# A change to a kernel

A Trainium2 kernel in Tile. Each change is traced through the code before it is run; then its result is given, and at the end why.

## The inputs

From the reference program:

~~~python
D_MODEL = 1024
BATCH = 1
SEQ = 256
DEPTH = 2
N_EVEN = (DEPTH + 1) // 2
N_ODD = DEPTH // 2
POOL_WINDOWS = (2, 4, 8, 16)
POOL_GROUPS = len(POOL_WINDOWS)
POOL_GROUP_DIM = D_MODEL // POOL_GROUPS
SSM_EXPAND = 2
SSM_D_INNER = SSM_EXPAND * D_MODEL
SSM_HEAD_DIM = 64
SSM_N_HEADS = SSM_D_INNER // SSM_HEAD_DIM
SSM_N_GROUPS = 8
SSM_HEADS_PER_GROUP = SSM_N_HEADS // SSM_N_GROUPS
SSM_D_STATE = 128
SSM_CONV = 4
SSM_CHUNK = 128
SSM_BC_DIM = SSM_N_GROUPS * SSM_D_STATE
SSM_CONV_DIM = SSM_D_INNER + 2 * SSM_BC_DIM
SSM_IN_DIM = SSM_D_INNER + SSM_CONV_DIM + SSM_N_HEADS
D_FF_DENSE = 2816
N_EXPERTS = 8
TOP_K = 2
D_FF_EXPERT = 3584
NORM_EPS = 1e-6
SSM_NORM_EPS = 1e-5
DT_MIN = 1e-3
DT_MAX = 1e-1
kernel_name = "hybrid_pool_ssd_moe_trunk"
_drawn_inputs = setup_inputs
def setup_inputs(seed: int = 0) -> dict:
    key = jax.random.key(seed)
    ks = jax.random.split(key, 32)
    f32 = jnp.float32
    def nrm(k, shape, fan_in):
        return jax.random.normal(k, shape, f32) * (fan_in ** -0.5)
    def gain(k, shape):
        return 1.0 + 0.1 * jax.random.normal(k, shape, f32)
    dt0 = jnp.exp(jax.random.uniform(ks[14], (N_ODD, SSM_N_HEADS), f32)
                  * (np.log(DT_MAX) - np.log(DT_MIN)) + np.log(DT_MIN))
    dt_bias = dt0 + jnp.log(-jnp.expm1(-dt0))
    return {
        "x": jax.random.normal(ks[0], (BATCH, SEQ, D_MODEL), f32),
        "pool_norm_w": gain(ks[1], (N_EVEN, D_MODEL)),
        "pool_w": nrm(ks[2], (N_EVEN, POOL_GROUPS, POOL_GROUP_DIM, POOL_GROUP_DIM), POOL_GROUP_DIM),
        "pool_scale": 0.5 + 0.05 * jax.random.normal(ks[3], (N_EVEN, D_MODEL), f32),
        "dense_norm_w": gain(ks[4], (N_EVEN, D_MODEL)),
        "dense_w_gate": nrm(ks[5], (N_EVEN, D_MODEL, D_FF_DENSE), D_MODEL),
        "dense_w_up": nrm(ks[6], (N_EVEN, D_MODEL, D_FF_DENSE), D_MODEL),
        "dense_w_down": nrm(ks[7], (N_EVEN, D_FF_DENSE, D_MODEL), D_FF_DENSE),
        "ssd_norm_w": gain(ks[8], (N_ODD, D_MODEL)),
        "ssd_w_in": nrm(ks[9], (N_ODD, D_MODEL, SSM_IN_DIM), D_MODEL),
        "ssd_conv_w": 0.5 * jax.random.normal(ks[10], (N_ODD, SSM_CONV, SSM_CONV_DIM), f32),
        "ssd_conv_b": 0.02 * jax.random.normal(ks[11], (N_ODD, SSM_CONV_DIM), f32),
        "ssd_dt_bias": dt_bias,
        "ssd_a_log": jnp.log(jax.random.uniform(ks[12], (N_ODD, SSM_N_HEADS), f32, 1.0, 16.0)),
        "ssd_d": gain(ks[13], (N_ODD, SSM_N_HEADS)),
        "ssd_gate_norm_w": gain(ks[15], (N_ODD, SSM_D_INNER)),
        "ssd_w_out": nrm(ks[16], (N_ODD, SSM_D_INNER, D_MODEL), SSM_D_INNER),
        "moe_norm_w": gain(ks[17], (N_ODD, D_MODEL)),
        "moe_w_router": nrm(ks[18], (N_ODD, D_MODEL, N_EXPERTS), D_MODEL),
        "moe_w_gate": nrm(ks[19], (N_ODD, N_EXPERTS, D_MODEL, D_FF_EXPERT), D_MODEL),
        "moe_w_up": nrm(ks[20], (N_ODD, N_EXPERTS, D_MODEL, D_FF_EXPERT), D_MODEL),
        "moe_w_down": nrm(ks[21], (N_ODD, N_EXPERTS, D_FF_EXPERT, D_MODEL), D_FF_EXPERT),
        "final_norm_w": gain(ks[22], (D_MODEL,)),
    }
def setup_inputs(seed=0):
    import zlib
    import numpy as np
    out = dict(_drawn_inputs(seed))
    spreads = {}
    factors = {}
    for name, (base, spread) in spreads.items():
        noise = np.random.default_rng([zlib.crc32(name.encode()), seed]).standard_normal(out[name].shape)
        drawn = base * np.exp(spread * noise) if base else spread * noise
        out[name] = __import__('jax').numpy.asarray(drawn.astype(out[name].dtype))
    for name, factor in factors.items():
        out[name] = (out[name] * factor).astype(out[name].dtype)
    return out
~~~

## The kernel

This version passes the check below. Parts that the changes do not touch are left out, as marked.

~~~python
from contextlib import ExitStack
import concourse.bass as bass
import concourse.tile as tile
from concourse import mybir
from concourse._compat import with_exitstack
F32 = mybir.dt.float32
F32R = mybir.dt.float32r
BF16 = mybir.dt.bfloat16
I32 = mybir.dt.int32
AF = mybir.ActivationFunctionType
ALU = mybir.AluOpType
AX = mybir.AxisListType
P = 128
D = 1024
T = 256
WINDOWS = (2, 4, 8, 16)
NFD = 11
NPAIR = 4
NE = 8
NFB = 7
NEG = -1e30
C_PN, C_GN, C_CB, C_CW, C_DTB, C_AL, C_MN, C_RT = 0, 8, 24, 56, 184, 185, 186, 194
C_ID = 258
C_IOTA, C_INV, C_TRI8 = C_ID + 128, C_ID + 256, C_ID + 260
NCOL = C_ID + 324
B_ID, B_NEG, B_TRI, B_ONE, B_SEL = 0, 128, 256, 384, 512
NBF = 544
NU = 17
NQ = 9
NQA = 15
NU2 = 5
NHT = 2
HALF = P // 2
NWARM = 12
NWARM2 = 3
class Stream:
    def __init__(self, nc, unit, chunks):
        self.nc, self.chunks = nc, chunks
        self.pools, self.of, self.cur, self.total, self.clock = [], {}, [], 0, 0
        self.add_pool(unit, NU)
        self.nd = self.ns = self.nu = 0
        self.raw, self.parts = {}, {}
        self.used = self.live = self.reserve = 0
        self.look, self.hold = 2, 1
    def add_pool(self, pool, n):
        self.pools.append((pool, [0] * n))
        self.total += n
    def get(self, shape, dt=F32):
        self.used += 1
        assert self.used <= self.total, "units"
        pool, times = min((p for p in self.pools if p[1]), key=lambda p: p[1][0])
        times.pop(0)
        t = pool.tile(shape, dt, tag="u", name="u")
        self.of[id(t)] = (t, times)
        return t
    def put(self, *tiles):
        for t in tiles:
            self.clock += 1
            self.of.pop(id(t))[1].append(self.clock)
            self.used -= 1
    def pump(self, to=1 << 30):
        while self.nd < min(len(self.chunks), to):
            if self.total - self.used <= max(0, self.look + self.hold - self.live) + 1 + self.reserve:
                break
            src, scale = self.chunks[self.nd]
            t = self.get([P, src.shape[-1]])
            self.nc.sync.dma_start(t, src)
            self.raw[self.nd] = t
            self.nd += 1
    def ahead(self, to):
        while self.ns < min(to, len(self.chunks)):
            i = self.ns
            src, scale = self.chunks[i]
            n = src.shape[-1]
            if i not in self.raw:
# ... lines 76 to 78 left out
            if i == 0:
                for h in range(2):
                    c = slice(h * D, (h + 1) * D)
                    self.nc.scalar.activation(hi[:, c], raw[:, c], AF.Copy)
                    if h == 0:
                        self.nc.vector.tensor_sub(lo[:, c], raw[:, c], hi.bitcast(F32)[:, c])
                self.rest = lambda: (self.nc.vector.tensor_sub(lo[:, D:], raw[:, D:], hi.bitcast(F32)[:, D:]),
                                     self.put(raw))
            elif scale is None:
                self.nc.scalar.activation(hi, raw, AF.Copy)
                self.nc.vector.tensor_sub(lo, raw, hi.bitcast(F32))
            else:
                for p, s in enumerate(range(0, n, D)):
                    c, w = slice(s, s + D), scale[p]
                    self.nc.scalar.activation(hi[:, c], raw[:, c], AF.Copy, scale=w)
                    self.nc.vector.scalar_tensor_tensor(lo[:, c], raw[:, c], w, hi.bitcast(F32)[:, c],
                                                        op0=ALU.mult, op1=ALU.subtract)
# ... lines 96 to 100 left out
            self.pump()
    def next(self, k, look=None):
        self.ahead(self.nu + 1 + (self.look if look is None else look))
        hi, lo = self.parts.pop(self.nu)
        self.cur.append((hi, lo))
        self.nu += 1
        return (hi.rearrange("p (k f) -> p k f", k=k), lo.rearrange("p (k f) -> p k f", k=k))
    def done(self, n=1):
        for _ in range(n):
            self.put(*self.cur.pop(0))
        self.live -= n
        self.pump()
@with_exitstack
def trunk_kernel(ctx, tc, x, cols, bands, cbf, rows, dskip, poolw, dgate, dup, ddown, wdt, wxbc, wz, wout,
                 mgate, mup, mdown, out, stop=None):
    nc = tc.nc
    cst = ctx.enter_context(tc.tile_pool(name="cst", bufs=1))
    unit = ctx.enter_context(tc.tile_pool(name="unit", bufs=NU))
    qp = ctx.enter_context(tc.tile_pool(name="qp", bufs=NQ))
    sm = ctx.enter_context(tc.tile_pool(name="sm", bufs=1))
    psA = ctx.enter_context(tc.tile_pool(name="psA", bufs=4, space=bass.MemoryType.PSUM))
    psB = ctx.enter_context(tc.tile_pool(name="psB", bufs=4, space=bass.MemoryType.PSUM))
    ctx.enter_context(tc.manual_schedule())
    mm, act, dve, pool = nc.tensor.matmul, nc.scalar.activation, nc.vector, nc.gpsimd
    def pa(shape=(P, 512), dt=F32):
        return psA.tile(list(shape), dt, tag="a", name="a")
    one_tag = []
    def pb(shape=(P, 512), dt=F32):
        if one_tag:
            return pa(shape, dt)
        return psB.tile(list(shape), dt, tag="b", name="b")
    def q(shape=(P, 512), dt=F32):
        return qp.tile(list(shape), dt, tag="q", name="q")
    small_n = [0]
    def small(shape, dt=F32, bufs=1):
        small_n[0] += 1
        return sm.tile(list(shape), dt, name=f"s{small_n[0]}")
    xs = cst.tile([P, 2, D], F32, name="xs")
    col = cst.tile([P, NCOL], F32, name="col")
    cb = cst.tile([P, NBF], BF16, name="cb")
    rowp = ctx.enter_context(tc.tile_pool(name="rowp", bufs=1))
    def row(i, eng=None, pool=None):
        t = (pool or rowp).tile([P, D], F32, tag="row", name="row")
        (eng or nc.scalar).dma_start(t, bass.AP(tensor=rows.tensor, offset=rows.offset + i * D,
                                                ap=[[0, P], [1, D]]))
        return t
    core_scope = ctx.enter_context(ExitStack())
    padp = core_scope.enter_context(tc.tile_pool(name="padp", bufs=1))
    qap = core_scope.enter_context(tc.tile_pool(name="qap", bufs=NQA))
    def qa(shape=(P, 512), dt=F32):
        return qap.tile(list(shape), dt, tag="qa", name="qa")
# ... lines 152 to 154 left out
    dsk = cst.tile([P, 32], F32, name="dsk")
    chunks = [(poolw, None)]
    order = []
    for f in range(NFD):
# ... lines 159 to 162 left out
    for j in range(NPAIR):
        bc, xx = [wxbc[8 + j], wxbc[12 + j]], [wxbc[2 * j], wxbc[2 * j + 1]]
        order += [wz[0], wz[1], wdt] + bc + xx if j == 0 else [wz[2 * j]] + bc + [wz[2 * j + 1]] + xx
    chunks += [(a, None) for a in order]
    for o in range(8):
        chunks.append((wout[o], [col[:, C_GN + 2 * o + e:C_GN + 2 * o + e + 1] for e in range(2)]))
    nbs = NE * NFB
    def gu(src, b):
        return [(src[b // NFB, b % NFB, h], None) for h in range(2)]
    chunks += gu(mgate, 0) + gu(mup, 0)
    for b in range(nbs):
        if b + 1 < nbs:
            chunks += gu(mgate, b + 1) + gu(mup, b + 1)
        chunks += gu(mdown, b)
    chunks[-12:] = chunks[-12:-10] + chunks[-8:-4] + chunks[-10:-8] + chunks[-4:]
    end = chunks.pop()[0]
    chunks += [(end[:, :D], None), (end[:, D:], None)]
    st = Stream(nc, unit, chunks)
    U, free = st.get, st.put
    ident = col[:, C_ID:C_ID + P]
    iota1 = col[:, C_IOTA:C_IOTA + P]
    eps6 = cst.tile([P, 1], F32, name="eps6")
    eps5 = cst.tile([P, 1], F32, name="eps5")
    dve.memset(eps6, 1e-6)
    dve.memset(eps5, 1e-5)
    def table(f):
        act(small([P, 1]), eps6, f)
    def mean_square(src, junk, parts, h, on_act=True):
        c = slice(h * 512, (h + 1) * 512)
        if on_act:
            act(junk[:, c], src[:, c], AF.Square, accum_out=parts[:, h:h + 1])
        else:
            dve.scalar_tensor_tensor(junk[:, c], src[:, c], 1.0, src[:, c], op0=ALU.mult, op1=ALU.mult,
                                     accum_out=parts[:, h:h + 1])
    def rstd(parts):
        s1, rs = small([P, 1]), small([P, 1])
        dve.tensor_add(s1, parts[:, 0:1], parts[:, 1:2])
        act(s1, s1, AF.Sqrt, scale=1.0 / D, bias=eps6)
        dve.reciprocal(rs, s1)
        return rs
    def hilo(hi, lo, src):
        act(hi, src, AF.Copy)
        dve.tensor_sub(lo, src, hi.bitcast(F32))
    def norm(t, w, junk, add):
        parts = small([P, 2])
        for h in range(2):
            add(t, h)
            mean_square(xs[:, t], junk, parts, h)
        rs = rstd(parts)
        for h in range(2):
            c = slice(h * 512, (h + 1) * 512)
            dve.scalar_tensor_tensor(junk[:, c], xs[:, t, c], rs, w[:, c], op0=ALU.mult, op1=ALU.mult)
    def norm_T(t, junk, th, tl):
        for kk in range(2):
            ps = pb((P, 4, P))
            for k in range(4):
                nc.tensor.transpose(ps[:, k], junk[:, (4 * kk + k) * P:(4 * kk + k + 1) * P], ident)
            d = (slice(None), slice(4 * kk, 4 * kk + 4), slice(t * P, (t + 1) * P))
            hilo(th[d], tl[d], ps)
    def wst(ps, wh, wl, f, xh, xl, ks):
        n = len(ks)
        c = slice(f * P, (f + 1) * P)
        for i, k in enumerate(ks):
            mm(ps, wh[:, k, c], xh[:, k], start=i == 0, stop=False)
            mm(ps, wh[:, k, c], xl[:, k], start=False, stop=False)
        for i, k in enumerate(ks):
            mm(ps, wl[:, k, c], xh[:, k], start=False, stop=i == n - 1)
    between = []
    def rows_mm(acc, tiles, start, stop, by_half=False):
        n = len(tiles)
        ops = []
        for i, (lh, ll, wh, wl) in enumerate(tiles):
            ops += [(lh, wh, start and i == 0, False), (ll, wh, False, False)]
        for i, (lh, ll, wh, wl) in enumerate(tiles):
            ops.append((lh, wl, False, stop and i == n - 1))
        for hs in ((0,), (1,)) if by_half else ((0, 1),):
            for a, w, first, last in ops:
                for h in hs:
# ... lines 241 to 243 left out
    def finish(src):
        for t in range(2):
            nc.sync.dma_start(out.rearrange("(t p) d -> p t d", p=P)[:, t], src[:, t])
    st.look = 4
# ... lines 248 to 269 left out
    def half(t, h):
        c = slice(h * 512, (h + 1) * 512)
        act(hh[:, t, c], xs[:, t, c], AF.Copy, scale=rs2[t])
        return lambda: dve.scalar_tensor_tensor(hl[:, t, c], xs[:, t, c], rs2[t], hh.bitcast(F32)[:, t, c],
                                                op0=ALU.mult, op1=ALU.subtract)
    def root(t):
        dve.tensor_add(sums[t], parts2[t][:, 0:1], parts2[t][:, 1:2])
        act(sums[t], sums[t], AF.Sqrt, scale=1.0 / D, bias=eps6)
# ... lines 278 to 295 left out
    for t in range(2):
        for g in range(4):
            for c in range(2):
                ch = slice((2 * g + c) * P, (2 * g + c + 1) * P)
                o = pps[g][c][:, t * P:]
                b = band[:, g, 256:384] if t else band[:, g, :256]
                mm(o, hh[:, t, ch], b, start=t == 0, stop=False)
                mm(o, hl[:, t, ch], b, start=False, stop=t == 1)
    pTs = []
    for g in range(4):
        ph, pl = q((P, 2, T), F32R), q((P, 2, T), F32R)
        for c in range(2):
            w = col[:, C_PN + 2 * g + c:C_PN + 2 * g + c + 1]
            act(ph[:, c], pps[g][c], AF.Copy, scale=w)
            dve.scalar_tensor_tensor(pl[:, c], pps[g][c], w, ph.bitcast(F32)[:, c], op0=ALU.mult, op1=ALU.subtract)
        pTs.append((ph, pl))
    st.rest()
    free(bandu, band, hh, hl)
    pwh, pwl = st.next(8, 0)
    th, tl = U([P, 8, T], F32R), U([P, 8, T], F32R)
    acc = [[pa(), pa()] for t in range(2)]
    for i in range(NWARM2):
        mm(acc[0][0], warm[:, :P], warm[:, 512:], start=True, stop=True)
    def pool_y(t):
        for g in range(4):
            o = acc[t][g // 2][:, (g % 2) * 256:(g % 2) * 256 + 256]
            ph, pl = pTs[g]
            for c in range(2):
                l = slice(t * P, (t + 1) * P)
                mm(o, ph[:, c, l], pwh[:, 2 * g + c], start=c == 0, stop=False)
                mm(o, ph[:, c, l], pwl[:, 2 * g + c], start=False, stop=False)
                mm(o, pl[:, c, l], pwh[:, 2 * g + c], start=False, stop=c == 1)
    def add_pool(t, h):
        s = slice(h * 512, (h + 1) * 512)
        y = qa()
        if t:
            dve.tensor_mul(y, acc[t][h], w_scale[:, s])
        else:
            for i in range(2):
                g = slice(i * 256, i * 256 + 256)
                dve.scalar_tensor_tensor(y[:, g], acc[t][h][:, g], col[:, C_INV + 2 * h + i:C_INV + 2 * h + i + 1],
                                         w_scale[:, h * 512 + i * 256:h * 512 + i * 256 + 256],
                                         op0=ALU.mult, op1=ALU.mult)
        dve.tensor_add(xs[:, t, s], xs[:, t, s], y)
    def add_acc(t, h):
        s = slice(h * 512, (h + 1) * 512)
        dve.tensor_add(xs[:, t, s], xs[:, t, s], acc[t][h])
# ... lines 343 to 354 left out
    def first_block(t):
        l = slice(t * P, (t + 1) * P)
        ps = pb((P, 2, 256))
        for i, (wh, wl) in enumerate(first):
            for k in range(8):
                a, b = th[:, k, l], tl[:, k, l]
                mm(ps[:, i], a, wh[:, k], start=k == 0, stop=False)
                mm(ps[:, i], a, wl[:, k], start=False, stop=False)
                mm(ps[:, i], b, wh[:, k], start=False, stop=k == 7)
        return ps
    def first_act(ps):
        sil = q((P, 256))
        act(sil, ps[:, 0], AF.Silu)
        dve.tensor_mul(sil, sil, ps[:, 1])
        return sil
    st.ahead(3)
    norm(1, w_dense, xn[:, 1], add_pool)
    table(AF.Silu)
    first = [st.next(8, 0), st.next(8, 0)]
    f0 = first_block(0)
    norm_T(1, xn[:, 1], th, tl)
# ... lines 376 to 380 left out
    acc = [[pa(), pa()] for t in range(2)]
    def down(f, parts, w=None, ts=(0, 1)):
        dh, dl = w or st.next(2)
        for t in ts:
            l = slice(t * P, (t + 1) * P)
            rows_mm(acc[t], [(parts[0][:, c, l], parts[1][:, c, l], dh[:, c], dl[:, c]) for c in range(2)],
                    f == 0, f == NFD - 1, f == NFD - 1)
        if w is None:
            st.done()
    parts = []
    st.look = 2
    for f in range(NFD):
# ... lines 393 to 397 left out
        if f:
            gps = pb((P, 2, T))
            wh, wl = st.next(8)
            for c in range(2):
                wst(gps[:, c], wh, wl, c, th, tl, range(8))
            st.done()
            sil = q((P, 2, T))
            act(sil, gps, AF.Silu)
            ups = pb((P, 2, T))
            wh, wl = st.next(8)
            for c in range(2):
                wst(ups[:, c], wh, wl, c, th, tl, range(8))
            st.done()
            if f == 1:
# ... lines 412 to 424 left out
    st.reserve = 2
    last = [st.next(2, 2), st.next(2, 1)]
    for i in range(2):
        down(NFD - 2 + i, parts[NFD - 2 + i], last[i], (0,))
# ... lines 429 to 437 left out
    norm_T(0, xn[:, 0], thz, tlz)
    st.ahead(st.nu + 2)
    down(NFD - 1, parts[NFD - 1], last[1], (1,))
    st.done(2)
    norm(1, w_ssd, xn[:, 1], add_acc)
    st.reserve, st.look = 2, 2
    th, tl = thz, tlz
    nega = cst.tile([P, 1], F32, name="nega")
    nc.scalar.dma_start(dsk, bass.AP(tensor=dskip.tensor, offset=dskip.offset, ap=[[0, P], [1, 32]]))
    acs3 = padp.tile([96, T], BF16, name="acs3")
    tmaj = padp.tile([P, 2, P], F32, name="tmaj")
    def dt_part():
        wh, wl = st.next(8)
        dps = pb((P, T))
        wst(dps, wh, wl, 0, th, tl, range(8))
        st.done()
        act(nega, col[:, C_AL:C_AL + 1], AF.Exp)
# ... lines 455 to 461 left out
        kc = small([P, 8])
        for i, k in enumerate(odd):
            pool.memset(kc[:, i:i + 1], 1.0 / k)
        pool.tensor_scalar(r, e, 2.0, None, op0=ALU.add)
# ... lines 466 to 503 left out
        ps = pa((P, 2, P))
        for c in range(2):
            nc.tensor.transpose(ps[:, c], stk[:, c * P:(c + 1) * P], ident)
        act(tmaj, ps, AF.Copy)
        yield
    def hb(what, c, j):
        o = what * 32 + 8 * j
        return tmaj[:, c, o:o + 8, None].to_broadcast([P, 8, 64])
    pads = [padp.tile([P, 2, T + 4], F32, name=f"pad{i}") for i in range(2)]
# ... lines 513 to 515 left out
    def xbc_chunk(ct0):
        wh, wl = st.next(8)
        ps = pb((P, 2, T))
        for c in range(2):
            wst(ps[:, c], wh, wl, c, th, tl, range(8))
        st.done()
        pad = pads[npad[0] % 2]
        npad[0] += 1
        act(pad[:, :, 4:], ps, AF.Copy)
        r = q((P, 2, T))
        w = [[col[:, C_CW + 4 * (ct0 + c) + k:C_CW + 4 * (ct0 + c) + k + 1] for k in range(4)] for c in range(2)]
# ... lines 527 to 533 left out
        return r
    def z_tile(zps, t, i, wh, wl):
        l = slice(t * P, (t + 1) * P)
        for k in range(4):
            mm(zps[t], th[:, 4 * i + k, l], wh[:, k], start=i == 0 and k == 0, stop=False)
            mm(zps[t], tl[:, 4 * i + k, l], wh[:, k], start=False, stop=False)
        for k in range(4):
            mm(zps[t], th[:, 4 * i + k, l], wl[:, k], start=False, stop=i == 1 and k == 3)
    def z_chunk(zps, i):
        wh, wl = st.next(4)
        for t in range(2):
            z_tile(zps, t, i, wh, wl)
        st.done()
    yT = {}
    ssq = cst.tile([P, 2, NPAIR], F32, name="ssq")
    def core(j, B, C, X, sz):
# ... lines 550 to 552 left out
        bt = qa((P, 2, P))
        act(bt, bps, AF.Copy)
        xt = []
        def x_tokens(c):
            ps = pa((P, 2, 2, P))
            for i in range(2):
                for s in range(2):
                    nc.tensor.transpose(ps[:, i, s], X[i][:, s, c * P:(c + 1) * P], ident)
            xt.append(qa((P, 8, 64)))
            act(xt[c].rearrange("p h d -> p (h d)"), ps.rearrange("p i s d -> p (i s d)"), AF.Copy)
        x_tokens(0)
        yield
# ... lines 565 to 579 left out
        W = {}
# ... lines 581 to 599 left out
        S = qa((P, 2, 256))
        act(S, sps, AF.Copy)
        def diag(c):
            yps = pa((P, 8, 64))
            for h in range(8):
                mm(yps[:, h], W[h // 4, c][:, h % 4], xdt[c][:, h], start=True, stop=True)
            return yps
        def gated(c, eng):
            yf = xd[c].rearrange("p h d -> p (h d)")
            eng.tensor_mul(yf, yf, sz[c])
            return lambda: act(sz[c], yf, AF.Square, accum_out=ssq[:, c, j:j + 1])
# ... lines 611 to 626 left out
        if j % 2 == 0:
            yT[j // 2] = (U([P, 8, T], F32R), U([P, 8, T], F32R))
        yh, yl = yT[j // 2]
        for t in range(2):
            ps = pa((P, 4, P))
            for k in range(4):
                nc.tensor.transpose(ps[:, k], xd[t].rearrange("p h d -> p (h d)")[:, k * P:(k + 1) * P], ident)
            d = (slice(None), slice(4 * (j % 2), 4 * (j % 2) + 4), slice(t * P, (t + 1) * P))
            hilo(yh[d], yl[d], ps)
        square()
    cores = {}
    def step(*js):
        for j in js:
            if j in cores:
                next(cores[j], None)
    for j in range(NPAIR):
        zps = [pb(), pb()]
        if j == 0:
            zw = [st.next(4, 1), st.next(4, 0)]
            for i in range(2):
                z_tile(zps, 0, i, *zw[i])
# ... lines 648 to 653 left out
            dtg = dt_part()
            next(dtg)
        else:
            z_chunk(zps, 0)
            if j == 1:
                next(dtg)
            step(j - 2)
        B = xbc_chunk(16 + 2 * j)
        if j == 0:
            next(dtg)
        step(j - 2, j - 1)
        C = xbc_chunk(24 + 2 * j)
        if j == 1:
            next(dtg)
        step(j - 1)
        if j:
# ... lines 670 to 676 left out
        X = []
        for i in range(2):
            X.append(xbc_chunk(4 * j + 2 * i))
            act(X[i], X[i], AF.Silu)
            if j == 0:
                next(dtg)
            step(j - 1)
        cores[j] = core(j, B, C, X, sz)
# ... lines 685 to 688 left out
    def add_out(t, h):
        s = slice(h * 512, (h + 1) * 512)
        dve.scalar_tensor_tensor(xs[:, t, s], acc[t][h], rgr[:, t:t + 1], xs[:, t, s], op0=ALU.mult, op1=ALU.add)
    def route_x(t, h):
        s = slice(h * 512, (h + 1) * 512)
        xw = q()
        pool.tensor_mul(xw, xs[:, t, s], w_moe[:, s])
        act(hnh[:, t, s], xw, AF.Copy)
        return lambda eng: eng.tensor_sub(hnl[:, t, s], xw, hnh.bitcast(F32)[:, t, s])
    def route_T(t):
        xT = [q((P, 4, P)), q((P, 4, P))]
        for kk in range(2):
            ps = pa((P, 4, P))
            for k in range(4):
                nc.tensor.transpose(ps[:, k], xs[:, t, (4 * kk + k) * P:(4 * kk + k + 1) * P], ident)
            (act(xT[kk], ps, AF.Copy) if kk else dve.tensor_copy(xT[kk], ps))
        return xT
    def route_l(t, xT):
        lps = pa((P, 8))
        def part(k):
            return lambda: mm(lps, xT[k // 4][:, k % 4], rtw[:, k], start=k == 0, stop=k == 7)
        return lps, [part(k) for k in range(8)]
    def out_proj(o, w=None, ts=(0, 1), by_half=False):
        wh, wl = w or st.next(2)
        yh, yl = yT[o // 4]
        k = [(2 * o + e) % 8 for e in range(2)]
        for t in ts:
            l = slice(t * P, (t + 1) * P)
            rows_mm(acc[t], [(yh[:, k[e], l], yl[:, k[e], l], wh[:, e], wl[:, e]) for e in range(2)],
                    o == 0, o == 7, by_half)
        if w is None:
            st.done()
# ... lines 721 to 724 left out
    def choose(t):
        other = lg[:, t, None, :].to_broadcast([P, 8, 8])
        own = lg[:, t, :, None].to_broadcast([P, 8, 8])
        dve.tensor_tensor(cgt[:, t], other, own, op=ALU.is_gt)
        dve.tensor_tensor(ceq[:, t], other, own, op=ALU.is_equal)
        dve.tensor_mul(ceq[:, t], ceq[:, t], tri8)
        dve.tensor_add(cgt[:, t], cgt[:, t], ceq[:, t])
        dve.tensor_reduce(rank[:, t], cgt[:, t], axis=AX.X, op=ALU.add)
        dve.tensor_scalar(selb[:, t], rank[:, t], 1.5, None, op0=ALU.is_lt)
    st.reserve, st.look = 2, 2
    acc = [[pb(), pb()] for t in range(2)]
    for o in range(6):
        out_proj(o)
        step(*([NPAIR - 2, NPAIR - 1] if o < 2 else [NPAIR - 1]))
        if o == 3:
            free(*yT[0])
    step(NPAIR - 1)
    core_scope.close()
    unit2 = ctx.enter_context(tc.tile_pool(name="unit2", bufs=NU2))
    htp = ctx.enter_context(tc.tile_pool(name="htp", bufs=NHT))
    st.add_pool(unit2, NU2)
    def U2(shape, dt=F32):
        return unit2.tile(shape, dt, tag="u", name="u")
# ... lines 748 to 751 left out
    dve.reciprocal(rgr, rg)
    last = [st.next(2, 2), st.next(2, 1)]
    hnh, hnl = U([P, 2, D], F32R), U([P, 2, D], F32R)
    for i in range(2):
# ... lines 756 to 774 left out
    st.hold = 2
# ... lines 776 to 785 left out
    def keep_warm(n):
        for i in range(n):
            mm(wps, cb[:, B_ID:B_ID + P], cb[:, :512], start=True, stop=True)
# ... lines 789 to 802 left out
    pos1 = cst.tile([P, 2, 8], F32, name="pos1")
    dve.tensor_mul(pos1, pps, sel)
    nh, pos_o, pos_e = small([P, 8]), cst.tile([P, 2, 8], F32, name="pos_o"), cst.tile([P, 2, 8], F32, name="pos_e")
# ... lines 806 to 809 left out
    few = cst.tile([P, 8], F32, name="few")
    dve.tensor_scalar(few, cps, HALF + 0.5, None, op0=ALU.is_lt)
    many = cst.tile([P, 8], I32, name="many")
    dve.tensor_scalar(many, cps, HALF + 0.5, None, op0=ALU.is_gt)
    shift = cst.tile([P, P], F32R, name="shift")
    pool.memset(shift.bitcast(F32)[:, HALF:], 0.0)
    pool.tensor_copy(shift[:, :HALF], ident[:, HALF:])
    comb = cst.tile([P, 2, 8, 2], F32, name="comb")
    flag = cst.tile([P, 1], I32, name="flag")
    def combine():
        top, den, ex = small([P, 2]), small([P, 2]), small([P, 2, 8])
        for t in range(2):
            dve.tensor_scalar(lg[:, t], lg[:, t], rs2[t], None, op0=ALU.mult)
            pool.tensor_copy(comb[:, t, :, 1], rs2[t].to_broadcast([P, 8]))
        dve.tensor_reduce(top, lg, axis=AX.X, op=ALU.max)
        dve.tensor_sub(ex, lg, top[:, :, None].to_broadcast([P, 2, 8]))
        act(ex, ex, AF.Exp)
        dve.tensor_mul(ex, ex, sel)
        dve.tensor_reduce(den, ex, axis=AX.X, op=ALU.add)
        dve.reciprocal(den, den)
        dve.tensor_mul(comb[:, :, :, 0], ex, den[:, :, None].to_broadcast([P, 2, 8]))
        cmx = small([P, 1])
        dve.tensor_reduce(cmx, cps, axis=AX.X, op=ALU.max)
        dve.tensor_scalar(flag, cmx, 128.5, None, op0=ALU.is_gt)
# ... lines 834 to 836 left out
    def gather(e0, pos, alloc=U):
        pr = Pair()
        pr.D = q((P, 2, 2, P), F32R)
        Dp = pr.D.rearrange("p t e (s a) -> p t e s a", a=2)
        for a in range(2):
            dve.tensor_tensor(Dp[:, :, :, :, a], iota1[:, None, None, :HALF].to_broadcast([P, 2, 2, HALF]),
                              pos[a][:, :, e0:e0 + 2, None].to_broadcast([P, 2, 2, HALF]), op=ALU.is_equal)
        pr.x = [alloc([P, 8, 2, P], F32R) for e in range(2)]
        Dv = pr.D.rearrange("p t e s -> p t (e s)")
        if e0 == 0 and pos[2] is pos1:
            keep_warm(3)
        yield pr
        for kk in range(4):
            ph, pl = pa((P, 2, T)), pb((P, 2, T))
            for src, ps in ((hnh, ph), (hnl, pl)):
                for k in range(2):
                    c = slice((2 * kk + k) * P, (2 * kk + k + 1) * P)
                    for t in range(2):
                        mm(ps[:, k], src[:, t, c], Dv[:, t], start=t == 0, stop=t == 1)
            for e in range(2):
                s = slice(e * P, (e + 1) * P)
                act(pr.x[e][:, 2 * kk:2 * kk + 2, 0], ph[:, :, s], AF.Copy)
            for e in range(2):
                s = slice(e * P, (e + 1) * P)
                dve.tensor_copy(pr.x[e][:, 2 * kk:2 * kk + 2, 1], pl[:, :, s])
            if kk == 0:
                plain = q((P, 2, 2, P))
                dve.tensor_tensor(plain, iota1[:, None, None, :].to_broadcast([P, 2, 2, P]),
                                  pos[2][:, :, e0:e0 + 2, None].to_broadcast([P, 2, 2, P]), op=ALU.is_equal)
            yield pr
        ps = pb((P, 2, 2))
        for e in range(2):
            for i, one_hot in enumerate((pr.D.bitcast(F32), plain)):
                for t in range(2):
                    mm(ps[:, e, i:i + 1], one_hot[:, t, e], comb[:, t, e0 + e, i:i + 1], start=t == 0, stop=t == 1)
        pr.g = small([P, 2, 2])
        dve.tensor_copy(pr.g, ps)
        yield pr
    def transposed_slots(pr, e, dt=None):
        ps = pb((P, 2, P))
        for t in range(2):
            nc.tensor.transpose(ps[:, t], pr.D.bitcast(F32)[:, t, e], ident)
        dt = dt or sm.tile([P, 2, P], F32R, tag="dt", name="dt", bufs=2)
        act(dt, ps, AF.Copy)
        return dt
    def scatter_part(dt, yh, yl, t, h):
        ps = pa() if h else pb()
        mm(ps, dt[:, t], yh[h], start=True, stop=False)
        mm(ps, dt[:, t], yl[h], start=False, stop=True)
        s = slice(h * 512, (h + 1) * 512)
        dve.tensor_add(xs[:, t, s], xs[:, t, s], ps)
    def scatter(dt, yh, yl):
        for t in range(2):
            for h in range(2):
                scatter_part(dt, yh, yl, t, h)
    def gate_out(acc, g, y=None):
        y = y or [q(dt=F32R) for _ in range(4)]
        yh, yl = y[:2], y[2:]
        for h in range(2):
            act(yh[h], acc[h], AF.Copy, scale=g)
            dve.scalar_tensor_tensor(yl[h], acc[h], g, yh[h].bitcast(F32), op0=ALU.mult, op1=ALU.subtract)
        return yh, yl
    todo = []
    def either(e, large, small):
        ready = todo[:]
        todo.clear()
        def products(ops):
            for o in ops:
                mm(*o[:3], start=o[3], stop=o[4], skip_group_check=True)
        def fold(m, low, ps):
            mm(ps, m, low, start=False, stop=True, skip_group_check=True)
        with tc.If(many_r[e] > 0) as branch:
            n = len(large) - 4
            products(large[:n])
            for f, m, low, ps, _ in ready:
                if f != e:
                    fold(m, low, ps)
            products(large[n:])
        with branch.Else():
            n = len(small) - 4
            products(small[:n])
            for f, m, low, ps, _ in ready:
                fold(m, low, ps)
            products(small[n:])
        for t in ready:
            t[-1]()
    shifts = {}
    def later(e, ps, then):
        low = q(dt=F32R)
        act(low, ps, AF.Copy)
        todo.append((e, shifts.get(e, shift), low, ps, then))
    def gmm(ps, b):
        e = b // NFB
        x = pair[e // 2].x[e % 2]
        large, small = [], []
        for i, (wh, wl) in enumerate([st.next(4) for i in range(2)]):
            ends = [], []
            for k in range(4):
                kk, first, last = 4 * i + k, i == 0 and k == 0, i == 1 and k == 3
                both = x[:, kk].rearrange("p a s -> p (a s)")[:, ::2]
                large += [(ps, x[:, kk, 0], wh[:, k], first, False), (ps, x[:, kk, 1], wh[:, k], False, False)]
                ends[0].append((ps, x[:, kk, 0], wl[:, k], False, last))
                small.append((ps, both, wh[:, k], first, False))
                ends[1].append((ps, both, wl[:, k], False, last))
            large += ends[0]
            small += ends[1]
        if b == 1:
            either(e, large[:12], small[:8])
            either(e, large[12:], small[8:])
        else:
            either(e, large, small)
        st.done(2)
    pair = {}
    pr = None
    gen = gather(0, (pos_e, pos_o, pos1))
    for _ in range(5):
        pair[0] = next(gen)
    many_r = []
    def load_flag():
        e = len(many_r)
        many_r.append(nc.values_load(many[0:1, e:e + 1], engines=(mybir.EngineType.PE,), min_val=0, max_val=1,
                                     skip_runtime_bounds_check_because="a comparison's result"))
    load_flag()
    st.ahead(st.nu + 2)
    def gate(b):
        ps, sil, e = pa(), q(), b // NFB
        gmm(ps, b)
        def then():
            if b == 0:
                next(gen)
            act(sil, ps, AF.Silu, scale=pair[e // 2].g[:, e % 2, 1:2])
            if b == nbs - 1:
                table(AF.Sqrt)
        later(e, ps, then)
        return sil
    def up(b, sil):
        ps, e = pa(), b // NFB
        gmm(ps, b)
        later(e, ps, lambda: dve.scalar_tensor_tensor(sil, ps, pair[e // 2].g[:, e % 2, 1:2], sil,
                                                      op0=ALU.mult, op1=ALU.mult))
        return sil
    def Tr(h):
        ps = pb((P, 4, P))
        for k in range(4):
            nc.tensor.transpose(ps[:, k], h[:, k * P:(k + 1) * P], ident)
        hx = htp.tile([P, 4, P, 2], F32R, tag="ht", name="ht")
        hilo(hx[:, :, :, 0], hx[:, :, :, 1], ps)
        return hx
    def down_part(b, acc, hx, tiles):
        first, last = b % NFB == 0, b % NFB == NFB - 1
        large, small = [], []
        for ks, (dh, dl) in zip(tiles, [st.next(len(ks)) for ks in tiles]):
            ends = [], []
            for i, k in enumerate(ks):
                both = hx[:, k].rearrange("p s a -> p (s a)")[:, :P]
                for h in range(2):
                    c = slice(h * 512, (h + 1) * 512)
                    s, z = first and k == 0, last and k == 3
                    large.append((acc[h], hx[:, k, :, 0], dh[:, i, c], s, False))
                    small.append((acc[h], both, dh[:, i, c], s, False))
                    ends[0].append((acc[h], hx[:, k, :, 0], dl[:, i, c], False, z))
                    ends[1].append((acc[h], both, dl[:, i, c], False, z))
                for h in range(2):
                    large.append((acc[h], hx[:, k, :, 1], dh[:, i, slice(h * 512, (h + 1) * 512)], False, False))
            large += ends[0]
            small += ends[1]
        if len(tiles) == 1 and len(tiles[0]) == 1:
            large.sort(key=lambda o: o[0] is acc[1])
            small.sort(key=lambda o: o[0] is acc[1])
        either(b // NFB, large, small)
        st.done(len(tiles))
    both = ((0, 1), (2, 3))
    st.reserve = 0
    sil = gate(0)
    combine()
    h = up(0, sil)
    pend = gen = acc = None
    for b in range(nbs - 3):
        e, fb = b // NFB, b % NFB
        if e % 2 == 0 and fb == NFB - 4 and e + 2 < NE:
            st.reserve = 2
        if fb == NFB - 2 and e + 1 < NE:
            shifts[e + 1] = q((P, P), F32R)
            act(shifts[e + 1], shift, AF.Copy, scale=few[:, e + 1:e + 2])
        if fb == 2 and e + 1 < NE:
            load_flag()
        if b == 4:
            more = nc.values_load(flag[0:1, 0:1], min_val=0, max_val=1,
                                  skip_runtime_bounds_check_because="a comparison's result")
        sil = gate(b + 1)
        hx = Tr(h)
        if pend is not None:
            scatter(*pend)
            pend = None
        if e % 2 == 1 and fb == 0 and e + 1 < NE:
            gen = gather(e + 1, (pos_e, pos_o, pos1))
            st.reserve = 0
        if gen is not None:
            pair[e // 2 + 1] = next(gen)
            if fb == NFB - 2:
                gen = None
        h = up(b + 1, sil)
        if (b + 1) % NFB == NFB - 1:
            free(pair[e // 2].x[e % 2])
        if fb == 0:
            acc = [pb(), pb()]
            shifts.clear()
        pr = pair[e // 2]
        if fb == NFB - 1:
            dt = transposed_slots(pr, e % 2)
        down_part(b, acc, hx, both)
        if fb == NFB - 1:
            pend = (dt,) + gate_out(acc, pr.g[:, e % 2, 0:1])
    hT = []
    sil = gate(nbs - 2)
    hT.append(Tr(h))
    h = up(nbs - 2, sil)
    sil = gate(nbs - 1)
    h2 = up(nbs - 1, sil)
    hT.append(Tr(h))
    free(pr.x[1])
    dt = transposed_slots(pr, 1)
    down_part(nbs - 3, acc, hT[0], both)
    down_part(nbs - 2, acc, hT[1], both[:1])
    hT.append(Tr(h2))
    down_part(nbs - 2, acc, hT[1], both[1:])
    down_part(nbs - 1, acc, hT[2], both[:1])
    for k in both[1]:
        down_part(nbs - 1, acc, hT[2], ((k,),))
    assert st.nu == len(chunks)
    y = [U([P, 2, 512], F32R) for h in range(2)]
    scatter(dt, *gate_out(acc, pr.g[:, 1, 0:1], [y[h][:, i] for i in range(2) for h in range(2)]))
    one_tag.append(1)
    with tc.If(more > 0):
        pos2 = [small([P, 2, 8]) for a in range(3)]
        dve.tensor_scalar(pos2[2], pos1, -128.0, None, op0=ALU.add)
        dve.tensor_scalar(pos2[1], pos2[2], 0.5, None, op0=ALU.mult)
        dve.tensor_scalar(pos2[0], pos2[1], 0.5, None, op0=ALU.add)
        for e in range(NE):
            if e % 2 == 0:
                for pr2 in gather(e, pos2, U2):
                    pass
            acc2 = [pa(), pa()]
            for fb in range(NFB):
                pss = []
                for src in (mgate, mup):
                    ps = pa()
                    for i in range(2):
                        w = U2([P, 4, 512])
                        nc.sync.dma_start(w.rearrange("p k f -> p (k f)"), src[e, fb, i])
                        for k in range(4):
                            kk = 4 * i + k
                            mm(ps, pr2.x[e % 2].bitcast(F32)[:, kk, 0], w[:, k], start=kk == 0, stop=False)
                            mm(ps, pr2.x[e % 2].bitcast(F32)[:, kk, 1], w[:, k], start=False, stop=kk == 7)
                    pss.append(ps)
                h, g = q(), pr2.g[:, e % 2, 1:2]
                act(h, pss[0], AF.Silu, scale=g)
                dve.scalar_tensor_tensor(h, pss[1], g, h, op0=ALU.mult, op1=ALU.mult)
                ps = pb((P, 4, P))
                for k in range(4):
                    nc.tensor.transpose(ps[:, k], h[:, k * P:(k + 1) * P], ident)
                hT = q((P, 4, P))
                act(hT, ps, AF.Copy)
                for i in range(2):
                    w = U2([P, 2, D])
                    nc.sync.dma_start(w.rearrange("p k f -> p (k f)"), mdown[e, fb, i])
                    for k in range(2):
                        kk = 2 * i + k
                        for hf in range(2):
                            mm(acc2[hf], hT[:, kk], w[:, k, hf * 512:(hf + 1) * 512],
                               start=fb == 0 and kk == 0, stop=fb == NFB - 1 and kk == 3)
            dt2 = transposed_slots(pr2, e % 2, q((P, 2, P), F32R))
            scatter(dt2, *gate_out(acc2, pr2.g[:, e % 2, 0:1]))
    one_tag.clear()
    table(AF.Sqrt)
    ov = out.rearrange("(t p) d -> p t d", p=P)
    o = U([P, 2, D])
    jk = U([P, 2, D])
    sq = [small([P, 2]) for t in range(2)]
    def final(t, h):
        mean_square(xs[:, t], jk[:, t], sq[t], h)
        if t:
            s = slice(h * 512, (h + 1) * 512)
            pool.tensor_mul(o[:, 1, s], xs[:, 1, s], w_fin[:, s])
    sums, rs = [small([P, 1]) for t in range(2)], [small([P, 1]) for t in range(2)]
    def root(t):
        dve.tensor_add(sums[t], sq[t][:, 0:1], sq[t][:, 1:2])
        act(sums[t], sums[t], AF.Sqrt, scale=1.0 / D, bias=eps6)
    final(0, 0)
    final(0, 1)
    final(1, 0)
    root(0)
    final(1, 1)
    dve.reciprocal(rs[0], sums[0])
    for h in range(2):
        s = slice(h * 512, (h + 1) * 512)
        dve.scalar_tensor_tensor(o[:, 0, s], xs[:, 0, s], rs[0], w_fin[:, s], op0=ALU.mult, op1=ALU.mult)
        nc.sync.dma_start(ov[:, 0, s], o[:, 0, s])
        if h == 0:
            root(1)
            dve.reciprocal(rs[1], sums[1])
    for h in range(2):
        s = slice(h * 512, (h + 1) * 512)
        act(o[:, 1, s], o[:, 1, s], AF.Copy, scale=rs[1])
        nc.sync.dma_start(ov[:, 1, s], o[:, 1, s])
def _columns(v, n):
    return v.reshape(n, P).T
def layout(np, inputs):
    f32 = np.float32
    a = {k: np.asarray(v) for k, v in inputs.items()}
    r = {}
    r["x"] = a["x"].reshape(T, D)
    inv = np.ones((P, 4), f32)
    band = np.zeros((P, 4, 272), f32)
    tt = np.arange(P)[:, None]
    for g, w in enumerate(WINDOWS):
        to = np.arange(T)[None, :]
        cnt = np.minimum(to + 1, w)
        full = (to >= w - 1)
        m = ((tt <= to) & (tt > to - w)).astype(f32) - np.where(tt == to, cnt, 0)
        band[:, g, :144] = np.where(full, m / w, m)[:, :144]
        m = ((tt <= tt.T) & (tt > tt.T - w)).astype(f32) - np.where(tt == tt.T, w, 0)
        band[:, g, 144:] = m / w
        for i in range(w - 1):
            inv[i, g] = f32(1.0) / f32(i + 1)
    ident = np.eye(P, dtype=f32)
    iota1 = np.broadcast_to(np.arange(1, P + 1, dtype=f32), (P, P))
    tri8 = np.broadcast_to((np.arange(8)[None, :] < np.arange(8)[:, None]).astype(f32).reshape(1, 64), (P, 64))
    four = lambda v: np.concatenate([v.reshape(32, 1)] * 4, axis=0)
    r["cols"] = np.concatenate([
        _columns(a["pool_norm_w"], 8), _columns(a["ssd_gate_norm_w"], 16), _columns(a["ssd_conv_b"], 32),
        a["ssd_conv_w"].reshape(4, 32, P).transpose(2, 1, 0).reshape(P, 128),
        four(a["ssd_dt_bias"]), four(a["ssd_a_log"]),
        _columns(a["moe_norm_w"], 8),
        a["moe_w_router"].reshape(8, P, 8).transpose(1, 0, 2).reshape(P, 64),
        ident, iota1, inv, tri8], axis=1)
    bf = mybir.dt.np(BF16) if hasattr(mybir.dt, "np") else None
    if bf is None:
        import ml_dtypes
        bf = ml_dtypes.bfloat16
    negm = np.where(np.arange(P)[:, None] > np.arange(P)[None, :], f32(NEG), f32(0))
    tri = (np.arange(P)[:, None] <= np.arange(P)[None, :]).astype(f32)
    sel = (np.arange(P)[:, None] % 32 == np.arange(32)[None, :]).astype(f32)
    r["bands"] = band.reshape(P, 1088).astype(bf)
    r["cbf"] = np.concatenate([ident, negm, tri, np.ones((P, P), f32), sel], axis=1).astype(bf)
    r["rows"] = np.concatenate([a[k].reshape(1, D) for k in
                                ("pool_scale", "dense_norm_w", "ssd_norm_w", "moe_norm_w", "final_norm_w")], axis=0)
    r["dskip"] = a["ssd_d"].reshape(32)
    r["poolw"] = a["pool_w"].reshape(8, P, 256).transpose(1, 0, 2).reshape(P, 2048)
    def kf(w, n):
        return w.reshape(8, P, n, 256).transpose(2, 1, 0, 3).reshape(n, P, 2048)
    def kd(w, n):
        return w.reshape(n, 2, P, D).transpose(0, 2, 1, 3).reshape(n, P, 2048)
    r["dgate"] = kf(a["dense_w_gate"], NFD)
    r["dup"] = kf(a["dense_w_up"], NFD)
    r["ddown"] = kd(a["dense_w_down"], NFD)
    w_in = a["ssd_w_in"].reshape(D, 6176)
    w4 = w_in[:, 6144:]
    r["wdt"] = np.concatenate([w4] * 4, axis=1).reshape(8, P, P).transpose(1, 0, 2).reshape(P, 1024)
    r["wxbc"] = kf(w_in[:, 2048:6144], 16)
    r["wz"] = w_in[:, :2048].reshape(2, 4, P, 4, 512).transpose(3, 0, 2, 1, 4).reshape(8, P, 2048)
    r["wout"] = kd(a["ssd_w_out"], 8)
    for k, n in (("mgate", "moe_w_gate"), ("mup", "moe_w_up")):
        r[k] = a[n].reshape(NE, 2, 4, P, NFB, 512).transpose(0, 4, 1, 3, 2, 5).reshape(NE, NFB, 2, P, 2048)
    r["mdown"] = a["moe_w_down"].reshape(NE, NFB, 2, 2, P, D).transpose(0, 1, 2, 4, 3, 5).reshape(NE, NFB, 2, P, 2048)
    return r
_INS = ["x", "cols", "bands", "cbf", "rows", "dskip", "poolw", "dgate", "dup", "ddown", "wdt", "wxbc", "wz", "wout",
        "mgate", "mup", "mdown"]
def kernel(**inputs):
    import numpy as np
    import concourse.bacc as bacc
# ... lines 1208 to 1211 left out
    for name in _INS:
        v = np.ascontiguousarray(arrays[name])
        feed[f"in_{name}"] = v
        args.append(nc.dram_tensor(f"in_{name}", v.shape, mybir.dt.from_np(v.dtype), kind="ExternalInput").ap())
    args.append(nc.dram_tensor("out_0", (T, D), F32, kind="ExternalOutput").ap())
# ... lines 1217 to 1221 left out
~~~

## The check

Each version is built for the chip and then run in the instruction-level simulator with its race detector on. The run must end, and the outputs must be finite and agree with the reference within bounds. A version can fail by a data race, a semaphore race, a deadlock, NaN or inf, wrong values, a read of memory that it has not written, or a refusal by the build. The simulator fills memory that was never written with NaN and refuses most reads of bytes that still belong to an earlier tile. Tile gives a tile its slot at its first write; tiles of one tag take their slots in the order in which the code first writes them, while other ready work may be reordered; a deadlock over slots is found when the kernel is built. The race detector takes semaphore waits and drains, with what follows from them, as order. Queue order serves between TensorE's matmuls and transposes, except in the row-tile case below; on another engine it does not order a compute instruction's write after an earlier compute instruction's read, whatever the distance. It also counts as data races, when nothing orders them, two engines on one PSUM bank and 32-partition quadrant, reads included; two matmuls from different row tiles of one tiling mode into one bank and quadrant; and two Pool instructions in which different Q7 cores both read or both write the same 16 partitions, the cores being counted from each operand's start partition. A wait on an engine's compute instruction covers its earlier compute instructions. Most reads of SBUF or PSUM bytes last written under another tensor's name are refused, padding included.

## Change 1, to the kernel above

~~~diff
--- before.py
+++ after.py
@@ -929,7 +929,13 @@
         e = b // NFB
         x = pair[e // 2].x[e % 2]
         large, small = [], []
-        for i, (wh, wl) in enumerate([st.next(4) for i in range(2)]):
+        halves = [st.next(4) for i in range(1 if b == 1 else 2)]
+        for i in range(2):
+            if i == len(halves):
+                either(e, large, small)
+                large, small = [], []
+                halves.append(st.next(4))
+            wh, wl = halves[i]
             ends = [], []
             for k in range(4):
                 kk, first, last = 4 * i + k, i == 0 and k == 0, i == 1 and k == 3
@@ -940,17 +946,15 @@
                 ends[1].append((ps, both, wl[:, k], False, last))
             large += ends[0]
             small += ends[1]
-        if b == 1:
-            either(e, large[:12], small[:8])
-            either(e, large[12:], small[8:])
-        else:
-            either(e, large, small)
+        either(e, large, small)
         st.done(2)
     pair = {}
     pr = None
     gen = gather(0, (pos_e, pos_o, pos1))
-    for _ in range(5):
-        pair[0] = next(gen)
+    pair[0] = next(gen)
+    combine()
+    for _ in range(4):
+        next(gen)
     many_r = []
     def load_flag():
         e = len(many_r)
@@ -962,8 +966,6 @@
         ps, sil, e = pa(), q(), b // NFB
         gmm(ps, b)
         def then():
-            if b == 0:
-                next(gen)
             act(sil, ps, AF.Silu, scale=pair[e // 2].g[:, e % 2, 1:2])
             if b == nbs - 1:
                 table(AF.Sqrt)
@@ -1008,7 +1010,7 @@
     both = ((0, 1), (2, 3))
     st.reserve = 0
     sil = gate(0)
-    combine()
+    next(gen)
     h = up(0, sil)
     pend = gen = acc = None
     for b in range(nbs - 3):
@@ -1064,8 +1066,6 @@
     for k in both[1]:
         down_part(nbs - 1, acc, hT[2], ((k,),))
     assert st.nu == len(chunks)
-    y = [U([P, 2, 512], F32R) for h in range(2)]
-    scatter(dt, *gate_out(acc, pr.g[:, 1, 0:1], [y[h][:, i] for i in range(2) for h in range(2)]))
     one_tag.append(1)
     with tc.If(more > 0):
         pos2 = [small([P, 2, 8]) for a in range(3)]
@@ -1095,25 +1095,28 @@
                 ps = pb((P, 4, P))
                 for k in range(4):
                     nc.tensor.transpose(ps[:, k], h[:, k * P:(k + 1) * P], ident)
-                hT = q((P, 4, P))
-                act(hT, ps, AF.Copy)
+                hT2 = q((P, 4, P))
+                act(hT2, ps, AF.Copy)
                 for i in range(2):
                     w = U2([P, 2, D])
                     nc.sync.dma_start(w.rearrange("p k f -> p (k f)"), mdown[e, fb, i])
                     for k in range(2):
                         kk = 2 * i + k
                         for hf in range(2):
-                            mm(acc2[hf], hT[:, kk], w[:, k, hf * 512:(hf + 1) * 512],
+                            mm(acc2[hf], hT2[:, kk], w[:, k, hf * 512:(hf + 1) * 512],
                                start=fb == 0 and kk == 0, stop=fb == NFB - 1 and kk == 3)
             dt2 = transposed_slots(pr2, e % 2, q((P, 2, P), F32R))
             scatter(dt2, *gate_out(acc2, pr2.g[:, e % 2, 0:1]))
     one_tag.clear()
     table(AF.Sqrt)
+    y = [U([P, 2, 512], F32R) for h in range(2)]
+    yh, yl = gate_out(acc, pr.g[:, 1, 0:1], [y[h][:, i] for i in range(2) for h in range(2)])
     ov = out.rearrange("(t p) d -> p t d", p=P)
     o = U([P, 2, D])
     jk = U([P, 2, D])
     sq = [small([P, 2]) for t in range(2)]
     def final(t, h):
+        scatter_part(dt, yh, yl, t, h)
         mean_square(xs[:, t], jk[:, t], sq[t], h)
         if t:
             s = slice(h * 512, (h + 1) * 512)
~~~

### Trace

1. The diff, hunk by hunk.
 - a. `gmm`: for b == 1 the second `st.next(4)` moves behind a first `either`; the slices `large[:12]`/`small[:8]` go. Touches stream units (tag "u"), `todo`.
 - b. `combine()` moves between the first `next(gen)` and the other four. Touches `comb`, `lg`, `flag`, `cps`, ScalarE/VectorE order.
 - c. `next(gen)` leaves `then()` of `gate(0)`.
 - d. `next(gen)` takes the old place of `combine()`. Touches `pr.g`, one psB tile.
 - e. The final `gate_out` + `scatter` leave their place before `tc.If(more > 0)`.
 - f. `hT` renamed `hT2` inside the If.
 - g. `y` and `gate_out` come after the If; `scatter_part` moves into `final`. Touches `acc` (psB), `dt`, `pr.g`, `xs`, tags "a", "b", "u".

2. Hunk a, matmul lists. For b == 1, `halves` has length 1. Trip i=0 builds 8+4 = 12 large and 4+4 = 8 small entries. At i=1, `i == len(halves)`, so `either` gets these 12/8, equal to the old slices; the second half again gives 12/8. `first` is true only at i=0, k=0; `last` only at i=1, k=3. For other b the length is 2, and neither i=0 nor i=1 equals it. `st.done(2)` pops two entries of `cur` in both cases. The first `either` takes `todo`, the second finds it empty, as before.

3. Hunk a, stream. `st.next(4)` at i=1 calls `ahead`, which emits the ScalarE copy and VectorE subtract of a later chunk after the first If block rather than before it. The call stands outside any If, since `either` has returned. No unit is freed between the two calls in either version, so `used` reaches the same value. The allocation lines of `ahead` are left out.

4. Hunks b to d, generator count. `gather` yields 1 + 4 + 1 = 6 times. New order: yield 1 (`pair[0] = next(gen)`), yields 2 to 5 (`range(4)`), yield 6 after `gate(0)`. All yields give the same `pr`. Is `pr.g` defined before use? `gate(0)` only queues `then` through `later`; it runs in `for t in ready: t[-1]()` of the `either` within `up(0)`, which follows `next(gen)`. `pr.g = small([P, 2, 2])` is set by then. The matmuls reading `comb[:, t, e0 + e, i:i + 1]` follow `combine()`, which writes both `comb[..., 0]` and `comb[..., 1]`.

5. `combine()` earlier. It reads `lg`, `rs2`, `sel`, `cps`, all produced before `def combine`; `pos1` and `few` already read `sel` and `cps` there. `gather` does not read `lg`, which `combine` scales in place. If `cps` and `pps` are PSUM tiles (their lines are left out), the last read of `cps`, `tensor_reduce(cmx, cps, ...)`, now precedes the `pa`/`pb` tiles of the kk loop, which releases the slot sooner. New neighbours on VectorE are the `is_equal` ops and the `tensor_copy` out of `pl`; the operands all start at partition 0, so the two-quadrant hang case does not arise. The dependencies are on tile accesses, which Tile tracks.

6. The psB tile `ps = pb((P, 2, 2))` of yield 6 is written after the If of `gate(0)`, outside any branch, with `acc` still None. The four `pl` tiles before it have been read by `tensor_copy`. A slot is free.

7. Hunks e and g: what now lives across the If? `acc = [pb(), pb()]` from b = 49 (tag "b", 2 of 4 banks), `dt` (tag "dt", bufs 2), `pr.g` (unique small tile). Does the If body need these slots? `one_tag.append(1)` precedes it, so `pb` returns `pa(shape, dt)`: no "b" tile is made inside. `dt2` is built on `q((P, 2, P), F32R)`, so tag "dt" is untouched. `pr2.g` gets a new name through `small_n`. The body uses the names `acc2`, `pr2`, `dt2`, `hT2`, `h`, `g`, `ps`, `e`; `acc`, `pr`, `dt` are not rebound. Demand on tag "a" inside is unchanged, and no "a" tile is live on entry: the last `todo` entry, from `up(nbs - 1)`, is consumed by `down_part(nbs - 3, ...)` before `Tr(h2)`.

8. Is the branch taken? `flag` is `cmx > 128.5`. 256 tokens × 2 choices over 8 experts average 64 per expert, so it probably is not. If taken, it adds into `xs`; the last expert's add then follows it, and addition order changes only rounding. Routing inside uses `hnh`, `hnl`, `pos1`, `comb`, not `xs`.

9. Does `acc` stay intact in PSUM? Its last matmuls carry `stop` in `down_part(nbs - 1, acc, hT[2], ((3,),))`. The Trainium skill, PSUM — Partial Sum Buffer, states that `first_mm` clears bits only in the bank holding the output, and no data. The `acc` banks belong to live tiles until `gate_out` reads them, so nothing writes there. ScalarE and VectorE both read `acc[h]`, and the VectorE op also reads `yh[h]`, the ScalarE output, which orders the pair on that bank. It has one PSUM tensor input.

10. `y` indexing. The list is y[0][:,0], y[1][:,0], y[0][:,1], y[1][:,1]; `yh = y[:2]`, `yl = y[2:]`, indexed by h. The `y` line and this list are moved verbatim. The sequence of `U` calls y, y, o, jk is the same, and the If uses `U2` from `unit2` directly. One difference: a `y` drawn by `get` from `unit2` was formerly held at most until the scatter; now it is first written after the If, when the `U2` tiles are finished. That lowers pressure on the 5 slots. Raw units are all put: `st.nu == len(chunks)`.

11. `final` by hand, after `one_tag.clear()`. Calls: (0,0) `pb`, (0,1) `pa`, (1,0) `pb`, (1,1) `pa`: all four (t, h) quarters once each. Tag "b": `acc` holds 2, two more are wanted, total 4 of 4; the other earlier "b" tiles (`Tr`, `transposed_slots`) are released before the If. Each call adds into `xs[:, t, s]` before `mean_square` reads `src[:, c]` with c the same half, and before `pool.tensor_mul(o[:, 1, s], xs[:, 1, s], ...)`. `root(0)` follows both t=0 calls; `root(1)` comes after `final(1, 1)`. The output op for t=0 reads `xs[:, 0, s]` after both adds. The matmul pair has `start=True` then `stop=True`, float32r on both operands, 512 columns. The Pool op reads bytes VectorE wrote, a cross-engine dependency on one tile, with every operand from partition 0.

12. Removed waits. The scatter before the If ordered `xs` writes ahead of the block; the block's own `xs` adds now depend on the scatter of expert 6 (`pend` at b = 49), still tracked. `table(AF.Sqrt)` before the Copy activations costs nothing in correctness: the Trainium skill, ScalarE: Activation LUTs, says copy is in every set.

13. Weighing. No fault follows from the printed lines. The riskiest new access is `gate_out` reading `acc` and `scatter_part` reading `dt` after the conditional block; it is closed by `if one_tag: return pa(shape, dt)` and by the `q(...)` argument for `dt2`, which keep the block off those slots. Residual risk lies in slot order of tag "u" under `manual_schedule` for the moved `st.next(4)`, where `ahead` is partly left out; that would show as a build deadlock. The forecast is a pass.

Verdict before the run: it passes the check (chance of passing: 77 in 100).

### Result

The version passed the check. It also gave the right result on a Trainium2 chip.

## Why change 1 passed

A near version deadlocked:

~~~text
DeadlockException: Deadlock detected!
Tile u_14970 (needed by I-14960, BassTileConditionalBlock from kernel.py::1067) is waiting for a slot of tag 'u' (without tag= or offset=, a tile's tag is its name) of pool 'unit2' (bufs=5); only 1 of that tag's slots is held (by u_14911), but this control-flow block can't start until as many are free as its body uses.
If the tiles on a line above must be live at the same time, raise bufs= for their tag or give some of them another tag.
  line 1220, in kernel: with tile.TileContext(nc) as tc:
~~~

From that version to this one:

~~~diff
--- before.py
+++ after.py
@@ -1064,4 +1064,7 @@
     down_part(nbs - 2, acc, hT[1], both[1:])
     down_part(nbs - 1, acc, hT[2], both[:1])
+    for k in both[1]:
+        down_part(nbs - 1, acc, hT[2], ((k,),))
+    assert st.nu == len(chunks)
     one_tag.append(1)
     with tc.If(more > 0):
@@ -1106,7 +1109,4 @@
             scatter(dt2, *gate_out(acc2, pr2.g[:, e % 2, 0:1]))
     one_tag.clear()
-    for k in both[1]:
-        down_part(nbs - 1, acc, hT[2], ((k,),))
-    assert st.nu == len(chunks)
     table(AF.Sqrt)
     y = [U([P, 2, 512], F32R) for h in range(2)]
~~~

The fragile place is what stays live across `tc.If(more > 0)`. Its body draws tag "u" tiles from `unit2` through `U2`, and the stream draws from the same pool after `st.add_pool(unit2, NU2)`. The deciding rule comes from the message: a control-flow block cannot start until as many slots are free as its body uses.

The near version put the last two `down_part(nbs - 1, acc, hT[2], ((k,),))` calls after the block. Their weight chunks, fetched early by `pump` and `ahead`, held a unit until matmuls that follow the block. One tile, u_14911, held one of the 5 slots of `unit2`; it is likely such a raw, hi or lo unit, since the message does not say which. The block waited for that slot on behalf of u_14970, and the release waited for the block.

This version keeps that loop and `assert st.nu == len(chunks)` before `one_tag.append(1)`, as the passing kernel does, so every chunk is consumed and put by `st.done` first. What the change newly carries across the block is `acc` (tag "b"), `dt` (tag "dt") and `pr.g`. The body avoids the first two through `if one_tag: return pa(shape, dt)` and the `q((P, 2, P), F32R)` argument for `dt2`. The tiles `y`, `o` and `jk` are first written after the block. The result does not show whether the branch was taken.

The trace in hindsight. One detail is false: step 6 says that `acc` is still None at the moved `next(gen)`, but `pend = gen = acc = None` comes after `h = up(0, sil)`, and the last binding printed before it is `acc = [[pb(), pb()] for t in range(2)]` of the output projection. Step 6's conclusion that a slot is free holds, since the build passed. Steps 7 and 10 decided it: step 7 listed what the change newly carries across the block and showed that the body takes no "b" or "dt" slot; step 10 showed that `y` is first written after the block and cited `st.nu == len(chunks)`. The trace did not state the rule that the block needs its slots free on entry, and step 13 ranked `acc` and `dt` above `unit2`, the pool on which the near version deadlocked. The build settles step 13's doubt on slot order for the moved `st.next(4)`. Steps 3, 5 and 10 rested on left-out lines (`ahead`, `cps`, `pps`); step 8 guessed that the branch is not taken, which the result leaves open.

To carry over. When work is moved from before a `tc.If` block to after it, list every tile that then lives across the block, prefetched stream units included, and check its pool and tag against those that the body allocates. The block starts only when as many slots are free as its body uses.
